# A change to a kernel

A Trainium2 kernel in Tile. Each change is traced through the code before it is run; then its result is given, and at the end why.

## The inputs

From the reference program:

~~~python
D_MODEL = 1024
BATCH = 1
SEQ = 1024
DEPTH = 1
N_HEADS = 8
N_KV_HEADS = 2
HEAD_DIM = 64
ATTN_WIDTH = N_HEADS * HEAD_DIM
CONV_CH = D_MODEL - ATTN_WIDTH
N_IDX_HEADS = 8
IDX_DIM = 64
TOPK_MAX = 256
CONV_K = 31
D_FF = 4 * D_MODEL
ROPE_THETA = 500000.0
Q_BLOCK = 128
EPS = 1e-6
SPLITS = (ATTN_WIDTH, N_KV_HEADS * HEAD_DIM, N_KV_HEADS * HEAD_DIM,
          N_IDX_HEADS * IDX_DIM, IDX_DIM, N_IDX_HEADS, 2 * CONV_CH)
D_IN = ATTN_WIDTH + 4 * N_KV_HEADS * HEAD_DIM // 2 + N_IDX_HEADS * IDX_DIM + IDX_DIM + N_IDX_HEADS + 2 * CONV_CH
kernel_name = "hybrid_dsa_conformer_adaln_layer"
_drawn_inputs = setup_inputs
def setup_inputs(seed: int = 0) -> dict:
    key = jax.random.key(seed)
    ks = jax.random.split(key, 20)
    f32 = jnp.float32
    nrm = lambda k, shp, s: jax.random.normal(k, shp, f32) * s
    x = jax.random.normal(ks[0], (BATCH, SEQ, D_MODEL), f32)
    c = jax.random.normal(ks[1], (BATCH, D_MODEL), f32)
    offset = jax.random.randint(ks[2], (BATCH, 1), 0, 1024, dtype=jnp.int32)
    positions = offset + jnp.arange(SEQ, dtype=jnp.int32)[None, :]
    return {
        "x": x,
        "c": c,
        "positions": positions,
        "w_ada": nrm(ks[3], (DEPTH, D_MODEL, 6 * D_MODEL), 0.5 * D_MODEL ** -0.5),
        "b_ada": nrm(ks[4], (DEPTH, 6 * D_MODEL), 0.01),
        "g_mix": 1.0 + nrm(ks[5], (DEPTH, D_MODEL), 0.02),
        "w_in": nrm(ks[6], (DEPTH, D_MODEL, D_IN), D_MODEL ** -0.5),
        "conv_w": nrm(ks[7], (DEPTH, CONV_K, CONV_CH), CONV_K ** -0.5),
        "conv_b": nrm(ks[8], (DEPTH, CONV_CH), 0.01),
        "conv_norm_g": 1.0 + nrm(ks[9], (DEPTH, CONV_CH), 0.02),
        "conv_norm_b": nrm(ks[10], (DEPTH, CONV_CH), 0.01),
        "w_out": nrm(ks[11], (DEPTH, D_MODEL, D_MODEL), D_MODEL ** -0.5),
        "g_mlp": 1.0 + nrm(ks[12], (DEPTH, D_MODEL), 0.02),
        "w_up": nrm(ks[13], (DEPTH, D_MODEL, D_FF), D_MODEL ** -0.5),
        "w_down": nrm(ks[14], (DEPTH, D_FF, D_MODEL), D_FF ** -0.5),
        "g_final": 1.0 + nrm(ks[15], (D_MODEL,), 0.02),
    }
def setup_inputs(seed=0):
    import zlib
    import numpy as np
    out = dict(_drawn_inputs(seed))
    spreads = {}
    factors = {'b_ada': 3.574,
     'g_mix': 8.0,
     'conv_b': 53.506,
     'conv_norm_g': 108.381,
     'conv_norm_b': 200.0,
     'g_mlp': 17.474,
     'g_final': 21.138}
    for name, (base, spread) in spreads.items():
        noise = np.random.default_rng([zlib.crc32(name.encode()), seed]).standard_normal(out[name].shape)
        drawn = base * np.exp(spread * noise) if base else spread * noise
        out[name] = __import__('jax').numpy.asarray(drawn.astype(out[name].dtype))
    for name, factor in factors.items():
        out[name] = (out[name] * factor).astype(out[name].dtype)
    return out
~~~

## The kernel

This version passes the check below. Parts that the changes do not touch are left out, as marked.

~~~python
from contextlib import ExitStack
from fractions import Fraction
import concourse.bass as bass
import concourse.tile as tile
from concourse import mybir
from concourse._compat import with_exitstack
from concourse.masks import make_identity
FT = mybir.dt.float32
FR = mybir.dt.float32r
BF = mybir.dt.bfloat16
I32 = mybir.dt.int32
U8 = mybir.dt.uint8
AF = mybir.ActivationFunctionType
OP = mybir.AluOpType
S = 1024
D = 1024
KD = D // 128
NB = S // 128
NH = 8
# ... lines 20 to 25 left out
NEG = -3.0e38
EXCL = -1.0e30
# ... lines 28 to 33 left out
C2 = _part(TWO_PI - C1, 21)
C3 = _part(TWO_PI - C1 - C2, 33)
C4 = TWO_PI - C1 - C2 - C3
INV_FREQ = [500000.0 ** (-j / 8.0) for j in range(8)]
@with_exitstack
def layer(ctx, tc, x, c, positions, w_ada, b_ada, g_mix, w_in, conv_w, conv_b,
          conv_norm_g, conv_norm_b, w_out, g_mlp, w_up, w_down, g_final, out, dump=None):
    nc = tc.nc
    V, A, P, T, SP = nc.vector, nc.scalar, nc.gpsimd, nc.tensor, nc.sync
    x, positions = x[0], positions[0]
    w_ada, w_in, conv_w, w_out, w_up, w_down = (a[0] for a in (w_ada, w_in, conv_w, w_out, w_up, w_down))
    out = out[0]
    def dbg(name, ap):
        if dump and name in dump:
            SP.dma_start(dump[name], ap)
    const = ctx.enter_context(tc.tile_pool(name="const", bufs=1))
    wpool = ctx.enter_context(tc.tile_pool(name="wpool", bufs=1))
# ... lines 51 to 58 stand in the diff
        return big.tile([128, 8, 512], FR, name="half", bufs=4)
    def bcast_row(src, off, n):
        return bass.AP(tensor=src.tensor, offset=src.offset + off, ap=[[0, 128], [1, n]])
    def mm3(ps, ah, al, bh, bl, first, last):
        T.matmul(ps, ah, bh, start=first, stop=False)
        T.matmul(ps, ah, bl, start=False, stop=False)
        T.matmul(ps, al, bh, start=False, stop=last)
# ... lines 66 to 73 stand in the diff
        v = raw[:, :nch * cols].rearrange("p (k n) -> p k n", k=nch)
        o = 0
        for s, n in srcs:
            SP.dma_start(v[:, :, o:o + n], s)
            o += n
# ... lines 79 to 88 stand in the diff
    cwT = const.tile([128, 4, CK], FT, name="cwT")
# ... lines 90 to 96 stand in the diff
                    fill=EXCL, base=0, channel_multiplier=1)
    half_c = const.tile([128, 8], FT, name="half_c")
    P.memset(half_c, -0.5)
    cond = const.tile([128, 8], FT, name="cond")
    condb, bada, gmix, gmlp = vT[:, 0:8], vT[:, 8:56], vT[:, 56:64], vT[:, 64:72]
    convb, cng, cnb = vT[:, 72:76], vT[:, 76:80], vT[:, 80:84]
    def rsqrt(dst, ms, tmp, n):
        P.tensor_tensor(dst, ms, half_c[:, :n], op=OP.pow)
        V.tensor_tensor(tmp, ms, dst, op=OP.mult)
# ... lines 106 to 128 stand in the diff
        A.activation(cond, condb, AF.Silu)
        posf = st.tile([8, 128], FT, name="posf")
        V.tensor_copy(posf, posi)
        tq = tp_tile()
        T.transpose(tq[:, 0, :8], posf, ident[:8, :8])
        posT = st.tile([128, 8], FT, name="posT")
        V.tensor_copy(posT, tq[:, 0, :8])
        ang = st.tile([128, NB, 8], FT, name="ang")
        for j in range(8):
            V.tensor_scalar(ang[:, :, j], posT, INV_FREQ[j], None, op0=OP.mult)
        m, mh, ml, rr = (st.tile([128, NB, 8], FT, name=n) for n in ("m", "mh", "ml", "rr"))
        def rint(dst, src, k):
            V.tensor_scalar(dst, src, k, MAGIC, op0=OP.mult, op1=OP.add)
            V.tensor_scalar(dst, dst, MAGIC, None, op0=OP.subtract)
        def take(n, k):
            V.scalar_tensor_tensor(rr, n, -float(k), rr, op0=OP.mult, op1=OP.add)
        rint(m, ang, float(1 / (TWO_PI * 2048)))
        rint(mh, m, 1.0 / 512)
        V.tensor_scalar(mh, mh, 512.0, None, op0=OP.mult)
# ... lines 148 to 154 left out
        take(m, C1)
        take(m, C2)
        take(mh, 2048 * C3)
        take(ml, 2048 * C3)
        take(m, C3 + C4)
        take(mh, 2048 * C4)
        take(ml, 2048 * C4)
        V.tensor_scalar(rr, rr, 3.1415925, -3.1415925, op0=OP.min, op1=OP.max)
        A.activation(sn[:, :, 0:8], rr, AF.Sin)
        A.activation(ml, rr, AF.Abs)
        V.tensor_scalar(ml, ml, -1.0, 1.5707963267948966, op0=OP.mult, op1=OP.add)
        A.activation(cs[:, :, 0:8], ml, AF.Sin)
        V.tensor_copy(sn[:, :, 8:16], sn[:, :, 0:8])
        V.tensor_copy(cs[:, :, 8:16], cs[:, :, 0:8])
        tw = tp_tile()
        for j in range(4):
            T.transpose(tw[:, j, :CK], cwr[:, j * 128:(j + 1) * 128], ident[:CK, :CK])
# ... lines 172 to 178 stand in the diff
            col = slice(g0, g0 + 4)
            V.tensor_scalar(ms[:, col], ms[:, col], 1.0 / D, EPS, op0=OP.mult, op1=OP.add)
            rsqrt(rs[:, col], ms[:, col], tmp1[:, col], 4)
        for b in range(NB):
            V.tensor_scalar(xs[b], xs[b], rs[:, b:b + 1], None, op0=OP.mult)
            for q in range(2):
                t = tp_tile()
                for j in range(4):
                    k = 4 * q + j
                    T.transpose(t[:, j, :], xs[b][:, k * 128:(k + 1) * 128], ident)
# ... lines 189 to 199 stand in the diff
        V.scalar_tensor_tensor(a1, a1, 1.0, gmix, op0=OP.add, op1=OP.mult)
        for hf in range(2):
            hT[hf] = (half_tile(), half_tile())
        for k in range(KD):
            xk = xT[:, k, :]
            V.tensor_scalar(xk, xk, a1[:, k:k + 1], sh1[:, k:k + 1], op0=OP.mult, op1=OP.add)
            for hf in range(2):
                hi, lo = hT[hf]
                A.activation(hi[:, k, :], xk[:, hf * 512:(hf + 1) * 512], AF.Copy)
                (V if (k + hf) % 2 == 0 else P).tensor_tensor(
                    lo[:, k, :], xk[:, hf * 512:(hf + 1) * 512], hi[:, k, :].bitcast(FT), op=OP.subtract)
        for k in range(KD):
            dbg("hT", xT[:, k, :]) if k == 0 else None
    def hblk(b, k, s):
        return hT[b // 4][s][:, k, (b % 4) * 128:(b % 4 + 1) * 128]
    att = ctx.enter_context(ExitStack())
    at = att.enter_context(tc.tile_pool(name="att", bufs=1, reuse_waits="tile"))
    def win(c0, n, k0, nk):
        return w_in[k0 * 128:(k0 + nk) * 128, c0:c0 + n].rearrange("(k p) n -> p k n", p=128)
    kk = [at.tile([128, 4, 192], FT, name="kk", tag="glu", bufs=2) for _ in range(2)]
    vv = at.tile([128, NB, 128], FT, name="vv")
    wi = at.tile([128, NB, 8], FT, name="wi", bufs=1)
    pieces = []
# ... lines 223 to 237 stand in the diff
        cb = cs[:, b0:b0 + nb, :] if nb > 1 else cs[:, b0, None, :].to_broadcast([128, heads, 16])
        sb = sn[:, b0:b0 + nb, :] if nb > 1 else sn[:, b0, None, :].to_broadcast([128, heads, 16])
        V.tensor_tensor(ta, n16, cb, op=OP.mult)
        V.tensor_tensor(tb_, n16, sb, op=OP.mult)
        V.tensor_tensor(n16[:, :, 0:8], ta[:, :, 0:8], tb_[:, :, 8:16], op=OP.subtract)
        V.tensor_tensor(n16[:, :, 8:16], ta[:, :, 8:16], tb_[:, :, 0:8], op=OP.add)
    def rtmp(n):
        return (at.tile([128, 8, 16], FT, name="ra", bufs=1)[:, :n, :],
                at.tile([128, 8, 16], FT, name="rb", bufs=1)[:, :n, :])
    def stack_keys(col, tag):
        hi, lo = (at.tile([128, S], FR, name="keys", tag=tag, bufs=4) for _ in range(2))
        for g0 in (0, 4):
            kt = kk[g0 // 4]
            rope(kt[:, :, col:col + 16], g0, 4, 1, *rtmp(4))
            src = kt[:, :, None, col:col + 64].to_broadcast([128, 4, 2, 64])
            nh = at.tile([128, 4, 2, 64], FR, name="nh", tag="pt", bufs=4)
            nl = at.tile([128, 4, 2, 64], FR, name="nl", tag="pt", bufs=4)
            V.tensor_copy(nh, src)
            V.tensor_tensor(nl, src, nh.bitcast(FT), op=OP.subtract)
            for n, dst in ((nh, hi), (nl, lo)):
                t = tp_tile(FR)
                for i in range(4):
                    T.transpose(t[:, i, :], n[:, i, :, :], identr)
                A.copy(dst[:, g0 * 128:(g0 + 4) * 128], t.bitcast(FT).rearrange("p a b -> p (a b)"))
        return hi, lo
    kih, kil = stack_keys(128, "y")
    ks = [stack_keys(64 * g, "ks") for g in range(2)]
    def split_heads(src, nh):
        qs = at.tile([128, 8, 2, 64], FR, name="qs", bufs=1)
        v = src.rearrange("p (h d) -> p h d", d=64)
        A.activation(qs[:, :nh, 0, :], v, AF.Copy)
        V.tensor_tensor(qs[:, :nh, 1, :], v, qs[:, :nh, 0, :].bitcast(FT), op=OP.subtract)
        qT = []
        for h0 in range(0, nh, 4):
            t = tp_tile(FR)
            for i in range(4):
                T.transpose(t[:, i, :], qs[:, h0 + i, :, :], identr)
            qq = at.tile([128, 4, 128], FR, name="qT", bufs=3)
            (A.copy if h0 == 0 else V.tensor_copy)(qq, t.bitcast(FT))
            qT += [qq[:, i, :] for i in range(4)]
        return qT
    def spans(n):
        return [(0, n)] if n <= 512 else [(0, n // 2), (n // 2, n // 2)]
# ... lines 281 to 317 stand in the diff
        for k0 in (0, 4):
            h, l = load_w([(win(1352 + 128 * j, 128, k0, 4), 128), (win(1864 + 128 * j, 128, k0, 4), 128)], 4, 256)
            w += [(h[:, i, :], l[:, i, :]) for i in range(4)]
        gl = at.tile([128, CK - 1 + S], FT, name="glu", bufs=2)
        glus[j] = gl
        P.memset(gl[:, 0:CK - 1], 0.0)
        for hf in range(2):
            ph, pl = hT[hf]
            pa, pg = mm_tile(), mm_tile()
            for o, p in ((128, pg), (0, pa)):
# ... lines 328 to 334 stand in the diff
        y = at.tile([128, S], FT, name="y", tag="y", bufs=4)
        ych[j] = y
        gl = glus[j]
        V.tensor_scalar(y, gl[:, 0:S], cwT[:, j, 0:1], convb[:, j:j + 1], op0=OP.mult, op1=OP.add)
        for tap in range(1, CK):
            V.scalar_tensor_tensor(y, gl[:, tap:tap + S], cwT[:, j, tap:tap + 1], y, op0=OP.mult, op1=OP.add)
        dbg(f"y{j}", y)
# ... lines 342 to 358 stand in the diff
            T.matmul(ps, ones, acc[:, s * 512:(s + 1) * 512], start=True, stop=True)
            V.tensor_tensor(dst[:, s * 512:(s + 1) * 512], ps, dst[:, s * 512:(s + 1) * 512], op=OP.add)
    def ada_col(part, dst):
        acc = ada_part(part)
        ps = mm_tile(8)
        for k in range(KD):
            T.matmul(ps[:, k:k + 1], acc[:, k * 128:(k + 1) * 128], ones[:, 0:1], start=True, stop=True)
        V.tensor_tensor(dst, ps, bada[:, part * 8:part * 8 + 8], op=OP.add)
    bias = {0: caus[:, 128:256], 1: caus}
    bits = const.tile([128, 8], I32, name="bits")
    flag = const.tile([128, 8], I32, name="flag")
# ... lines 370 to 382 stand in the diff
        V.tensor_scalar(bits[:, cols], flag[:, cols], -(1 << 30), None, op0=OP.bitwise_xor)
        for bit in range(30, -1, -1):
            for b in bs:
                L = (b + 1) * 128
                col = slice(b, b + 1)
                sj = at.tile([128, S], U8, name="sj", bufs=1)[:, :L]
                A.activation(sj, score[b], AF.Sign, bias=bits[:, col].bitcast(FT), accum_out=cnt[:, col])
                V.tensor_scalar(flag[:, col], cnt[:, col], float(2 * TOPK - 1 - L), float(1 << bit),
# ... lines 391 to 396 stand in the diff
            thr = thrs[:, col]
            V.tensor_scalar(thr, bits[:, col].bitcast(FT), -1.0, None, op0=OP.mult)
            count(b, thr, OP.is_gt, cnt)
            V.tensor_scalar(cnt[:, col], cnt[:, col], float(TOPK), 5.9604652e-08, op0=OP.is_ge, op1=OP.mult)
            V.tensor_scalar(thr2[:, col], thr, -1.0, None, op0=OP.mult)
            V.tensor_tensor(thr2[:, col], thr2[:, col], thr, op=OP.max)
            V.scalar_tensor_tensor(thr, thr2[:, col], cnt[:, col], thr, op0=OP.mult, op1=OP.add)
            count(b, thr, OP.is_gt, cnt)
            V.tensor_scalar(cnt[:, col], cnt[:, col], -1.0, float(TOPK), op0=OP.mult, op1=OP.add)
            e = at.tile([128, S], BF, name="e", tag="pt", bufs=4)[:, :L]
            r = at.tile([128, S], FT, name="r", tag="qs", bufs=1)[:, :L]
            V.tensor_scalar(e, score[b], thr, None, op0=OP.is_equal)
            V.tensor_tensor_scan(r, e, e, 0.0, op0=OP.add, op1=OP.bypass)
            V.scalar_tensor_tensor(e, r, cnt[:, col], e, op0=OP.is_gt, op1=OP.mult)
            V.scalar_tensor_tensor(e, score[b], thr, e, op0=OP.is_lt, op1=OP.add)
# ... lines 412 to 425 stand in the diff
            kh, kl = ks[h // 4]
            sb = at.tile([128, S], FT, name="sb", bufs=3)[:, :L]
# ... lines 428 to 434 stand in the diff
                                       op1=OP.max, accum_out=mx[:, i:i + 1])
            if len(sp) == 2:
                V.tensor_tensor(mx[:, 0:1], mx[:, 0:1], mx[:, 1:2], op=OP.max)
            V.tensor_scalar(mx[:, 2:3], mx[:, 0:1], -0.125, None, op0=OP.mult)
            A.activation(sb, sb, AF.Exp, bias=mx[:, 2:3], scale=0.125, accum_out=rsum[:, h:h + 1])
            for i0 in range(0, b + 1, 4):
                ni = min(4, b + 1 - i0)
                t = tp_tile()
                for i in range(ni):
                    T.transpose(t[:, i, :], sb[:, (i0 + i) * 128:(i0 + i + 1) * 128], ident)
                pt = at.tile([128, 4, 128], FT, name="pt", tag="pt", bufs=4)
                A.copy(pt[:, :ni, :], t[:, :ni, :])
                for i in range(ni):
                    T.matmul(po[:, h * 64:(h + 1) * 64], pt[:, i, :],
                             vv[:, i0 + i, 64 * (h // 4):64 * (h // 4) + 64],
                             start=(i0 + i == 0), stop=(i0 + i == b))
        rinv = at.tile([128, 8], FT, name="rinv", bufs=2)
        V.reciprocal(rinv, rsum)
        o = at.tile([128, 512], FT, name="o", tag="qn", bufs=2)
        V.tensor_tensor(o.rearrange("p (h d) -> p h d", d=64), po.rearrange("p (h d) -> p h d", d=64),
                        rinv[:, :, None].to_broadcast([128, 8, 64]), op=OP.mult)
        dbg(f"o{b}", o)
        t = tp_tile()
        for i in range(4):
            T.transpose(t[:, i, :], o[:, i * 128:(i + 1) * 128], ident)
        put(mix[b // 4], slice(0, 4), b, t)
    def put(pair, ks_, b, t):
        hi, lo = pair
        cols = slice((b % 4) * 128, (b % 4 + 1) * 128)
        A.copy(hi[:, ks_, cols], t)
        V.tensor_tensor(lo[:, ks_, cols], t, hi[:, ks_, cols].bitcast(FT), op=OP.subtract)
    def conv_norm(b):
        t = tp_tile()
        for j in range(4):
            T.transpose(t[:, j, :], ych[j][:, b * 128:(b + 1) * 128], ident)
        st6 = at.tile([128, 6], FT, name="st6", bufs=2)
        mv = at.tile([128, 4], FT, name="mv", bufs=2)
        V.bn_stats(st6, t.rearrange("p a b -> p (a b)"))
        V.bn_aggr(mv[:, 0:2], st6)
        V.tensor_scalar(mv[:, 1:2], mv[:, 1:2], EPS, None, op0=OP.add)
        rsqrt(mv[:, 2:3], mv[:, 1:2], mv[:, 3:4], 1)
        yn = at.tile([128, 4, 128], FT, name="yn", tag="qn", bufs=2)
        V.tensor_scalar(yn, t, mv[:, 0:1], mv[:, 2:3], op0=OP.subtract, op1=OP.mult)
        t = tp_tile()
        ys = at.tile([128, 4, 128], FT, name="ys", tag="pt", bufs=4)
        for j in range(4):
# ... lines 481 to 524 stand in the diff
        mh_, ml_ = mix[hf]
        x2 = {}
        for b in range(4):
            x2[b] = at.tile([128, D], FT, name="x2", tag="y", bufs=4)
            SP.dma_start(x2[b], x[(4 * hf + b) * 128:(4 * hf + b + 1) * 128, :])
        for n0 in range(4):
            w = []
            for k0 in (0, 4):
                h, l = load_w([(w_out[k0 * 128:(k0 + 4) * 128, n0 * 256:(n0 + 1) * 256]
                                .rearrange("(k p) n -> p k n", p=128), 256)], 4, 256)
                w += [(h[:, i, :], l[:, i, :]) for i in range(4)]
            cols = slice(n0 * 256, (n0 + 1) * 256)
            for b in range(4):
                ps = mm_tile(256)
                for k in range(KD):
                    mm3(ps, mh_[:, k, b * 128:(b + 1) * 128], ml_[:, k, b * 128:(b + 1) * 128], *w[k],
                        k == 0, k == KD - 1)
                tm = at.tile([128, 256], FT, name="tm2", tag="pt", bufs=4)
                V.tensor_tensor(tm, ps, gt1[:, cols], op=OP.mult)
                V.tensor_tensor(x2[b][:, cols], x2[b][:, cols], tm, op=OP.add)
        h2T[hf] = (half_tile(), half_tile())
        for b in range(4):
            bb = 4 * hf + b
            SP.dma_start(x2_d[bb * 128:(bb + 1) * 128, :], x2[b])
            dbg(f"x2{bb}", x2[b])
            jk = at.tile([128, S], U8, name="sj", bufs=1)
            q4 = at.tile([128, 4], FT, name="q4", bufs=2)
            A.activation(jk, x2[b], AF.Square, accum_out=q4[:, 0:1])
            V.tensor_scalar(q4[:, 1:2], q4[:, 0:1], 1.0 / D, EPS, op0=OP.mult, op1=OP.add)
            rsqrt(q4[:, 2:3], q4[:, 1:2], q4[:, 3:4], 1)
            V.tensor_scalar(x2[b], x2[b], q4[:, 2:3], None, op0=OP.mult)
            for q in range(2):
                t = tp_tile()
                hr = at.tile([128, 4, 128], FT, name="hr", tag="pt", bufs=4)
                for j in range(4):
                    k = 4 * q + j
                    T.transpose(t[:, j, :], x2[b][:, k * 128:(k + 1) * 128], ident)
# ... lines 562 to 578 stand in the diff
        w = []
        for k0 in (0, 4):
            h, l = load_w([(w_up[k0 * 128:(k0 + 4) * 128, f0:f0 + 256].rearrange("(k p) n -> p k n", p=128), 256)],
                          4, 256)
            w += [(h[:, i, :], l[:, i, :]) for i in range(4)]
        uh, ul, wd = {}, {}, {}
        for fc in range(2):
            uh[fc] = ml_.tile([128, S], FR, name="uh", bufs=3)
# ... lines 587 to 598 stand in the diff
                A.copy(uh[fc][:, cols], rl)
                V.tensor_tensor(ul[fc][:, cols], rl, uh[fc][:, cols].bitcast(FT), op=OP.subtract)
# ... lines 601 to 606 stand in the diff
                cols = slice(s * 512, (s + 1) * 512)
                for fc in range(2):
                    r = slice(b * 128, (b + 1) * 128)
                    mm3(ps, uh[fc][:, r], ul[fc][:, r], wd[fc][0][:, cols], wd[fc][1][:, cols], fc == 0, fc == 1)
                if fg == 0:
                    A.copy(acc[b][:, cols], ps)
                else:
                    V.tensor_tensor(acc[b][:, cols], ps, acc[b][:, cols], op=OP.add)
            if fg == NG - 1:
                xr = ml_.tile([128, D], FT, name="xr", bufs=2)
                SP.dma_start(xr, x2_d[b * 128:(b + 1) * 128, :])
                V.tensor_tensor(acc[b], acc[b], gt2, op=OP.mult)
                V.tensor_tensor(acc[b], acc[b], xr, op=OP.add)
                q4 = ml_.tile([128, 4], FT, name="q4", bufs=2)
                A.activation(xr, acc[b], AF.Square, accum_out=q4[:, 0:1])
                V.tensor_scalar(q4[:, 1:2], q4[:, 0:1], 1.0 / D, EPS, op0=OP.mult, op1=OP.add)
                rsqrt(q4[:, 2:3], q4[:, 1:2], q4[:, 3:4], 1)
                V.scalar_tensor_tensor(acc[b], acc[b], q4[:, 2:3], gfin, op0=OP.mult, op1=OP.mult)
                SP.dma_start(out[b * 128:(b + 1) * 128, :], acc[b])
_INS = ["x", "c", "positions", "w_ada", "b_ada", "g_mix", "w_in", "conv_w", "conv_b", "conv_norm_g",
        "conv_norm_b", "w_out", "g_mlp", "w_up", "w_down", "g_final"]
def kernel(**inputs):
# ... lines 629 to 637 left out
    args.append(nc.dram_tensor("out_0_dram", (1, S, D), FT, kind="ExternalOutput").ap())
# ... lines 639 to 642 left out
~~~

## The check

Each version is built for the chip and then run in the instruction-level simulator with its race detector on. The run must end, and the outputs must be finite and agree with the reference within bounds. A version can fail by a data race, a semaphore race, a deadlock, NaN or inf, wrong values, a read of memory that it has not written, or a refusal by the build. The simulator fills memory that was never written with NaN and refuses most reads of bytes that still belong to an earlier tile. Tile gives a tile its slot at its first write; tiles of one tag take their slots in the order in which the code first writes them, while other ready work may be reordered; a deadlock over slots is found when the kernel is built. The race detector takes semaphore waits and drains, with what follows from them, as order. Queue order serves between TensorE's matmuls and transposes, except in the row-tile case below; on another engine it does not order a compute instruction's write after an earlier compute instruction's read, whatever the distance. It also counts as data races, when nothing orders them, two engines on one PSUM bank and 32-partition quadrant, reads included; two matmuls from different row tiles of one tiling mode into one bank and quadrant; and two Pool instructions in which different Q7 cores both read or both write the same 16 partitions, the cores being counted from each operand's start partition. A wait on an engine's compute instruction covers its earlier compute instructions. Most reads of SBUF or PSUM bytes last written under another tensor's name are refused, padding included.

## Change 1, to the kernel above

~~~diff
--- before.py
+++ after.py
@@ -51,8 +51,10 @@
     big = ctx.enter_context(tc.tile_pool(name="big", bufs=1))
     dram = ctx.enter_context(tc.tile_pool(name="dram", bufs=1, space=bass.MemoryType.DRAM))
     psum = ctx.enter_context(tc.tile_pool(name="psum", bufs=1, space=bass.MemoryType.PSUM))
-    def mm_tile(n=512, dt=FT):
-        return psum.tile([128, n], dt, name="mm", bufs=5)
+    def mm_tile(n=512):
+        return psum.tile([128, n], FT, name="mm", bufs=3)
+    def mc_tile(n=512):
+        return psum.tile([128, n], FT, name="mc", bufs=2)
     def tp_tile(dt=FT):
         return psum.tile([128, 4, 128], dt, name="tp", bufs=2)
     def half_tile():
@@ -66,8 +68,9 @@
     def split_w(raw, n, lo_engine=None):
         hi = wpool.tile([128, 1024], FR, name="whi", bufs=4)
         lo = wpool.tile([128, 1024], FR, name="wlo", bufs=4)
-        A.activation(hi[:, :n], raw[:, :n], AF.Copy)
-        (lo_engine or P).tensor_tensor(lo[:, :n], raw[:, :n], hi[:, :n].bitcast(FT), op=OP.subtract)
+        with tc.high_priority(offset=3000):
+            A.activation(hi[:, :n], raw[:, :n], AF.Copy)
+            (lo_engine or P).tensor_tensor(lo[:, :n], raw[:, :n], hi[:, :n].bitcast(FT), op=OP.subtract)
         return hi, lo
     def load_w(srcs, nch, cols, lo_engine=None):
         raw = wpool.tile([128, 1024], FT, name="wraw", bufs=2)
@@ -79,10 +82,8 @@
         hi, lo = split_w(raw, nch * cols, lo_engine)
         return (hi[:, :nch * cols].rearrange("p (k n) -> p k n", k=nch),
                 lo[:, :nch * cols].rearrange("p (k n) -> p k n", k=nch))
-    ident = const.tile([128, 128], FT, name="ident")
-    make_identity(nc, ident)
     identr = const.tile([128, 128], FR, name="identr")
-    V.tensor_copy(identr, ident)
+    ident = identr.bitcast(FT)
     ones = const.tile([128, 128], FT, name="ones")
     P.memset(ones, 1.0)
     vT = const.tile([128, 84], FT, name="vT")
@@ -90,7 +91,6 @@
     cs = const.tile([128, NB, 16], FT, name="cs")
     sn = const.tile([128, NB, 16], FT, name="sn")
     modT = const.tile([128, 32], FT, name="modT")
-    gt1 = const.tile([128, D], FT, name="gt1", tag="row", bufs=1)
     caus = const.tile([128, 256], BF, name="caus")
     P.memset(caus, 0.0)
     P.affine_select(caus[:, 128:256], caus[:, 128:256], pattern=[[-1, 128]], compare_op=OP.is_ge,
@@ -106,23 +106,27 @@
         V.tensor_tensor(tmp, tmp, dst, op=OP.mult)
         V.tensor_scalar(tmp, tmp, -0.5, 1.5, op0=OP.mult, op1=OP.add)
         V.tensor_tensor(dst, dst, tmp, op=OP.mult)
+    q_d = dram.tile([S, 512], FT, name="q_d")
+    qi_d = dram.tile([S, 512], FT, name="qi_d")
+    x2_d = dram.tile([S, D], FT, name="x2_d")
     hT = {}
     with tc.tile_pool(name="start", bufs=1, reuse_waits="tile") as st:
+        idf = st.tile([128, 128], FT, name="idf")
+        make_identity(nc, idf)
+        V.tensor_copy(identr, idf)
         rows = st.tile([84, 128], FT, name="rows")
         cwr = st.tile([CK, CCH], FT, name="cwr")
         posi = st.tile([8, 128], I32, name="posi")
-        xs = [st.tile([128, D], FT, name="xs", bufs=4) for _ in range(NB)]
+        xs = [st.tile([128, D], FT, name="xs", bufs=8) for _ in range(NB)]
         SP.dma_start(rows[0:8], c.rearrange("o (k p) -> (o k) p", p=128))
         SP.dma_start(posi, positions.rearrange("(k p) -> k p", p=128))
-        for b in range(4):
+        for b in range(NB):
             SP.dma_start(xs[b], x[b * 128:(b + 1) * 128, :])
         r0 = 8
         for a, n in ((b_ada, 48), (g_mix, 8), (g_mlp, 8), (conv_b, 4), (conv_norm_g, 4), (conv_norm_b, 4)):
             A.dma_start(rows[r0:r0 + n], a.rearrange("o (k p) -> (o k) p", p=128))
             r0 += n
         A.dma_start(cwr, conv_w)
-        for b in range(4, NB):
-            SP.dma_start(xs[b], x[b * 128:(b + 1) * 128, :])
         tv = tp_tile()
         T.transpose(tv[:, 0, :84], rows, ident[:84, :84])
         V.tensor_copy(vT, tv[:, 0, :84])
@@ -172,7 +176,7 @@
         V.tensor_copy(cwT, tw[:, :, :CK])
         xT = st.tile([128, KD, S], FT, name="xT")
         ms, rs, tmp1 = (st.tile([128, 8], FT, name=n) for n in ("ms", "rs", "tmp1"))
-        junk = st.tile([128, D], BF, name="junk")
+        junk = st.tile([128, D], U8, name="junk")
         for b in range(NB):
             A.activation(junk, xs[b], AF.Square, accum_out=ms[:, b:b + 1])
         for g0 in (0, 4):
@@ -189,11 +193,13 @@
                 (V.tensor_copy if q else A.copy)(xT[:, 4 * q:4 * q + 4, b * 128:(b + 1) * 128], t)
         pa = mm_tile()
         for k in range(KD):
-            wa = st.tile([128, 2 * D], FT, name="wa", bufs=4)
-            A.dma_start(wa, w_ada[k * 128:(k + 1) * 128, 0:2 * D])
-            for j in range(16):
-                T.matmul(pa[:, j:j + 1], wa[:, j * 128:(j + 1) * 128], cond[:, k:k + 1],
-                         start=(k == 0 and j == 0), stop=(k == KD - 1 and j == 15), skip_group_check=True)
+            for part in range(2):
+                wa = st.tile([128, D], FT, name="wa", bufs=6)
+                SP.dma_start(wa, w_ada[k * 128:(k + 1) * 128, part * D:(part + 1) * D])
+                for i in range(8):
+                    j = 8 * part + i
+                    T.matmul(pa[:, j:j + 1], wa[:, i * 128:(i + 1) * 128], cond[:, k:k + 1],
+                             start=(k == 0 and j == 0), stop=(k == KD - 1 and j == 15), skip_group_check=True)
         V.tensor_tensor(modT[:, 0:16], pa[:, 0:16], bada[:, 0:16], op=OP.add)
         sh1 = modT[:, 0:8]
         a1 = modT[:, 8:16]
@@ -223,15 +229,16 @@
     for k0, nk in ((0, 3), (3, 3), (6, 2)):
         h, l = load_w([(win(512, 256, k0, nk), 256), (win(1280, 72, k0, nk), 72)], nk, 328, V if k0 < 6 else P)
         pieces += [(h[:, i, :], l[:, i, :]) for i in range(nk)]
-    for g0 in (0, 4):
-        ps = [mm_tile(328) for _ in range(4)]
+    for g0, gn in ((0, 3), (3, 3), (6, 2)):
+        ps = [mm_tile(328) for _ in range(gn)]
         for k in range(KD):
-            for i in range(4):
+            for i in range(gn):
                 mm3(ps[i], hblk(g0 + i, k, 0), hblk(g0 + i, k, 1), *pieces[k], k == 0, k == KD - 1)
-        for i in range(4):
-            A.copy(kk[g0 // 4][:, i, 0:128], ps[i][:, 0:128])
+        for i in range(gn):
+            kt = kk[(g0 + i) // 4][:, (g0 + i) % 4, :]
+            A.copy(kt[:, 0:128], ps[i][:, 0:128])
             V.tensor_copy(vv[:, g0 + i, :], ps[i][:, 128:256])
-            A.copy(kk[g0 // 4][:, i, 128:192], ps[i][:, 256:320])
+            A.copy(kt[:, 128:192], ps[i][:, 256:320])
             V.tensor_scalar(wi[:, g0 + i, :], ps[i][:, 320:328], float(NH ** -0.5), None, op0=OP.mult)
     def rope(v3, b0, nb, heads, ta, tb_):
         n16 = v3
@@ -281,37 +288,41 @@
     order = [7, 6, 5, 4, 3, 2]
     score = {b: at.tile([128, S], FT, name="sb", bufs=3)[:, :(b + 1) * 128] if b > 5 else
              at.tile([128, (b + 1) * 128], FT, name=f"score{b}") for b in order}
-    for g in range(2):
-        w = []
-        for k0 in (0, 4):
-            h, l = load_w([(win(768 + 256 * g, 256, k0, 4), 256)], 4, 256)
-            w += [(h[:, i, :], l[:, i, :]) for i in range(4)]
-        for b in order:
-            ps = mm_tile(256)
-            for k in range(KD):
-                mm3(ps, hblk(b, k, 0), hblk(b, k, 1), *w[k], k == 0, k == KD - 1)
-            qn = at.tile([128, 512], FT, name="qn", bufs=2)[:, :256]
-            A.copy(qn, ps)
-            rope(qn.rearrange("p (h d) -> p h d", d=64)[:, :, 0:16], b, 1, 4, *rtmp(4))
-            qT = split_heads(qn, 4)
-            for i in range(4):
-                wcol = wi[:, b, 4 * g + i:4 * g + i + 1]
-                for s0, n in spans((b + 1) * 128):
-                    ps = mm_tile(n)
-                    T.matmul(ps, qT[i], kih[:, s0:s0 + n], start=True, stop=False)
-                    T.matmul(ps, qT[i], kil[:, s0:s0 + n], start=False, stop=True)
-                    rl = at.tile([128, 512], FT, name="rl", tag="pt", bufs=4)[:, :n]
-                    A.activation(rl, ps, AF.Relu, scale=0.125)
-                    sc = score[b][:, s0:s0 + n]
-                    if g == 0 and i == 0:
-                        V.tensor_scalar(sc, rl, wcol, None, op0=OP.mult)
-                    else:
-                        V.scalar_tensor_tensor(sc, rl, wcol, sc, op0=OP.mult, op1=OP.add)
-            if g == 1:
-                d = score[b][:, b * 128:(b + 1) * 128]
-                P.affine_select(d, d, pattern=[[-1, 128]], compare_op=OP.is_ge, fill=NEG, base=0,
-                                channel_multiplier=1)
-                dbg(f"score{b}", score[b])
+    def proj_heads(c0, blocks, dst):
+        for g in range(2):
+            w = []
+            for k0 in (0, 4):
+                h, l = load_w([(win(c0 + 256 * g, 256, k0, 4), 256)], 4, 256)
+                w += [(h[:, i, :], l[:, i, :]) for i in range(4)]
+            for b in blocks:
+                ps = mm_tile(256)
+                for k in range(KD):
+                    mm3(ps, hblk(b, k, 0), hblk(b, k, 1), *w[k], k == 0, k == KD - 1)
+                qe = at.tile([128, 512], FT, name="qe", tag="fe", bufs=2)[:, :256]
+                A.copy(qe, ps)
+                rope(qe.rearrange("p (h d) -> p h d", d=64)[:, :, 0:16], b, 1, 4, *rtmp(4))
+                SP.dma_start(dst[b * 128:(b + 1) * 128, 256 * g:256 * g + 256], qe)
+    def load_heads(src, b):
+        qn = at.tile([128, 512], FT, name="qn", bufs=2)
+        SP.dma_start(qn, src[b * 128:(b + 1) * 128, :])
+        return split_heads(qn, 8)
+    def index_scores(b):
+        qT = load_heads(qi_d, b)
+        for h in range(NH):
+            for s0, n in spans((b + 1) * 128):
+                ps = mc_tile(n)
+                T.matmul(ps, qT[h], kih[:, s0:s0 + n], start=True, stop=False)
+                T.matmul(ps, qT[h], kil[:, s0:s0 + n], start=False, stop=True)
+                rl = at.tile([128, 512], FT, name="rl", tag="pt", bufs=4)[:, :n]
+                A.activation(rl, ps, AF.Relu, scale=0.125)
+                sc = score[b][:, s0:s0 + n]
+                if h == 0:
+                    V.tensor_scalar(sc, rl, wi[:, b, h:h + 1], None, op0=OP.mult)
+                else:
+                    V.scalar_tensor_tensor(sc, rl, wi[:, b, h:h + 1], sc, op0=OP.mult, op1=OP.add)
+        d = score[b][:, b * 128:(b + 1) * 128]
+        P.affine_select(d, d, pattern=[[-1, 128]], compare_op=OP.is_ge, fill=NEG, base=0, channel_multiplier=1)
+        dbg(f"score{b}", score[b])
     ych, glus = {}, {}
     def glu_chunk(j):
         w = []
@@ -328,7 +339,7 @@
                 for k in range(KD):
                     h, l = w[k]
                     mm3(p, h[:, o:o + 128], l[:, o:o + 128], ph[:, k, :], pl[:, k, :], k == 0, k == KD - 1)
-            sg = at.tile([128, 512], FT, name="sg", tag="pt", bufs=4)
+            sg = at.tile([128, 512], FT, name="sg", tag="fe", bufs=2)
             A.activation(sg, pg, AF.Sigmoid)
             V.tensor_tensor(gl[:, CK - 1 + hf * 512:CK - 1 + (hf + 1) * 512], pa, sg, op=OP.mult)
     def conv_chunk(j):
@@ -342,17 +353,14 @@
     def ada_part(part):
         acc = at.tile([128, D], FT, name="acc", tag="y", bufs=4)
         for k in range(KD):
-            wa = wpool.tile([128, D], FT, name="wraw", bufs=2)
+            wa = acc if k == 0 else at.tile([128, D], FT, name="wa", tag="y" if k % 2 else "sb",
+                                            bufs=4 if k % 2 else 3)
             SP.dma_start(wa, w_ada[k * 128:(k + 1) * 128, part * D:(part + 1) * D])
-            if k == 0:
-                P.tensor_scalar(acc, wa, cond[:, 0:1], None, op0=OP.mult)
-            else:
-                tm = at.tile([128, D], FT, name="tm", tag="y", bufs=4)
-                P.tensor_scalar(tm, wa, cond[:, k:k + 1], None, op0=OP.mult)
-                P.tensor_tensor(acc, acc, tm, op=OP.add)
+            P.tensor_scalar(wa, wa, cond[:, k:k + 1], None, op0=OP.mult)
+            if k:
+                P.tensor_tensor(acc, acc, wa, op=OP.add)
         return acc
-    def ada_row(part, dst, pool, tag):
-        acc = ada_part(part)
+    def ada_row(part, dst, acc):
         SP.dma_start(dst, bcast_row(b_ada, part * D, D))
         for s in range(2):
             ps = mm_tile()
@@ -370,13 +378,13 @@
     cnt = const.tile([128, 8], FT, name="cnt")
     thrs = const.tile([128, 8], FT, name="thrs")
     thr2 = const.tile([128, 8], FT, name="thr2")
-    def topk(bs):
+    def count(b, thr, op, dst):
+        jk = at.tile([128, S], U8, name="jk", bufs=1)[:, :(b + 1) * 128]
+        V.tensor_scalar(jk, score[b], thr, 0.0, op0=op, op1=OP.add, accum_out=dst[:, b:b + 1])
+    def search(bs):
         n = len(bs)
         c0 = bs[-1]
         cols = slice(c0, c0 + n)
-        def count(b, thr, op, dst):
-            jk = at.tile([128, S], U8, name="jk", bufs=1)[:, :(b + 1) * 128]
-            V.tensor_scalar(jk, score[b], thr, 0.0, op0=op, op1=OP.add, accum_out=dst[:, b:b + 1])
         for b in bs:
             count(b, 0.0, OP.is_ge, cnt)
         V.tensor_scalar(flag[:, cols], cnt[:, cols], float(TOPK), -1.0, op0=OP.is_lt, op1=OP.mult)
@@ -391,6 +399,7 @@
                                 op0=OP.is_lt, op1=OP.mult)
                 V.scalar_tensor_tensor(bits[:, col], bits[:, col], (1 << (bit - 1)) if bit else 0, flag[:, col],
                                        op0=OP.bitwise_xor, op1=OP.bitwise_xor)
+    def select(bs):
         for b in bs:
             L = (b + 1) * 128
             col = slice(b, b + 1)
@@ -412,14 +421,10 @@
             bt = at.tile([128, L], BF, name=f"bias{b}") if b > 5 else score[b].bitcast(BF)[:, :L]
             V.tensor_scalar(bt, e, EXCL, None, op0=OP.mult)
             bias[b] = bt
-    q_d = dram.tile([S, 512], FT, name="q_d")
-    x2_d = dram.tile([S, D], FT, name="x2_d")
     mix = {}
     def attention(b):
         L = (b + 1) * 128
-        qn = at.tile([128, 512], FT, name="qn", bufs=2)
-        SP.dma_start(qn, q_d[b * 128:(b + 1) * 128, :])
-        qT = split_heads(qn, 8)
+        qT = load_heads(q_d, b)
         po = psum.tile([128, 512], FT, name="po")
         rsum = at.tile([128, 8], FT, name="rsum", bufs=2)
         for h in range(NH):
@@ -428,7 +433,7 @@
             mx = at.tile([128, 4], FT, name="mx", bufs=4)
             sp = spans(L)
             for i, (s0, n) in enumerate(sp):
-                ps = mm_tile(n)
+                ps = mc_tile(n)
                 T.matmul(ps, qT[h], kh[:, s0:s0 + n], start=True, stop=False)
                 T.matmul(ps, qT[h], kl[:, s0:s0 + n], start=False, stop=True)
                 V.tensor_tensor_reduce(sb[:, s0:s0 + n], ps, bias[b][:, s0:s0 + n], 1.0, NEG, op0=OP.add,
@@ -481,44 +486,37 @@
             T.transpose(t[:, j, :], yn[:, j, :], ident)
             A.activation(ys[:, j, :], t[:, j, :], AF.Silu, bias=cnb[:, j:j + 1], scale=cng[:, j:j + 1])
         put(mix[b // 4], slice(4, 8), b, ys)
-    def q_proj():
-        for g in range(2):
-            w = []
-            for k0 in (0, 4):
-                h, l = load_w([(win(256 * g, 256, k0, 4), 256)], 4, 256)
-                w += [(h[:, i, :], l[:, i, :]) for i in range(4)]
-            for b in range(NB):
-                ps = mm_tile(256)
-                for k in range(KD):
-                    mm3(ps, hblk(b, k, 0), hblk(b, k, 1), *w[k], k == 0, k == KD - 1)
-                qn = at.tile([128, 512], FT, name="qn", bufs=2)[:, :256]
-                A.copy(qn, ps)
-                rope(qn.rearrange("p (h d) -> p h d", d=64)[:, :, 0:16], b, 1, 4, *rtmp(4))
-                SP.dma_start(q_d[b * 128:(b + 1) * 128, 256 * g:256 * g + 256], qn)
+    sh2, a2 = modT[:, 16:24], modT[:, 24:32]
+    proj_heads(768, order, qi_d)
+    for b in order:
+        index_scores(b)
     glu_chunk(0)
+    search([7, 6])
+    acc_g = ada_part(2)
+    ada_col(3, sh2)
+    ada_col(4, a2)
+    V.scalar_tensor_tensor(a2, a2, 1.0, gmlp, op0=OP.add, op1=OP.mult)
+    conv_chunk(0)
     glu_chunk(1)
-    q_proj()
-    topk([7, 6])
-    conv_chunk(0)
     conv_chunk(1)
     glu_chunk(2)
     glu_chunk(3)
-    topk([5, 4])
-    topk([3, 2])
-    ada_row(2, gt1, const, "row")
-    ada_col(3, modT[:, 16:24])
-    ada_col(4, modT[:, 24:32])
-    sh2, a2 = modT[:, 16:24], modT[:, 24:32]
-    V.scalar_tensor_tensor(a2, a2, 1.0, gmlp, op0=OP.add, op1=OP.mult)
+    proj_heads(0, [7, 6, 5, 4, 3, 2, 1, 0], q_d)
+    select([7, 6])
+    search([5, 4])
+    mix[1] = (half_tile(), half_tile())
+    attention(7)
+    attention(6)
+    select([5, 4])
+    search([3, 2])
+    attention(5)
+    attention(4)
     conv_chunk(2)
     conv_chunk(3)
-    mix[1] = (half_tile(), half_tile())
-    for b in (7, 6, 5, 4):
-        attention(b)
-    for b in (7, 6, 5, 4):
-        conv_norm(b)
+    gt1 = at.tile([128, D], FT, name="gt1", tag="glu", bufs=2)
+    ada_row(2, gt1, acc_g)
     mix[0] = (half_tile(), half_tile())
-    for b in (3, 2, 1, 0):
+    for b in (7, 6, 5, 4, 3, 2, 1, 0):
         conv_norm(b)
     h2T = {}
     def out_proj(hf):
@@ -562,17 +560,27 @@
                     A.activation(hr[:, j, :], t[:, j, :], AF.Identity, bias=sh2[:, k:k + 1],
                                  scale=a2[:, k:k + 1])
                 put(h2T[hf], slice(4 * q, 4 * q + 4), bb, hr)
+    select([3, 2])
     out_proj(1)
     for b in (3, 2, 1, 0):
         attention(b)
     out_proj(0)
-    gt2 = const.tile([128, D], FT, name="gt2", tag="row", bufs=1)
-    ada_row(5, gt2, const, "row")
     att.close()
     ml_ = ctx.enter_context(tc.tile_pool(name="mlp", bufs=1, reuse_waits="tile"))
     gfin = ml_.tile([128, D], FT, name="gfin")
     SP.dma_start(gfin, bcast_row(g_final, 0, D))
     acc = {b: ml_.tile([128, D], FT, name=f"acc{b}") for b in range(NB)}
+    gt2 = ml_.tile([128, D], FT, name="gt2")
+    def gate2():
+        acc2 = ml_.tile([128, D], FT, name="acc2")
+        for k in range(KD):
+            wa = ml_.tile([128, D], FT, name="wa", tag="xr", bufs=2)
+            SP.dma_start(wa, w_ada[k * 128:(k + 1) * 128, 5 * D:6 * D])
+            if k:
+                V.scalar_tensor_tensor(acc2, wa, cond[:, k:k + 1], acc2, op0=OP.mult, op1=OP.add)
+            else:
+                V.tensor_scalar(acc2, wa, cond[:, 0:1], None, op0=OP.mult)
+        ada_row(5, gt2, acc2)
     NG = F_FF // 256
     for fg in range(NG):
         f0 = fg * 256
@@ -587,12 +595,12 @@
             ul[fc] = ml_.tile([128, S], FR, name="ul", bufs=3)
             for hf in (1, 0):
                 hh, hl = h2T[hf]
-                ps = mm_tile()
+                ps = mc_tile()
                 for k in range(KD):
                     wh, wl = w[k]
                     mm3(ps, wh[:, fc * 128:(fc + 1) * 128], wl[:, fc * 128:(fc + 1) * 128], hh[:, k, :], hl[:, k, :],
                         k == 0, k == KD - 1)
-                rl = ml_.tile([128, 512], FT, name="rl", bufs=3)
+                rl = ml_.tile([128, 512], FT, name="rl", bufs=2)
                 A.activation(rl, ps, AF.Relu)
                 V.tensor_tensor(rl, rl, rl, op=OP.mult)
                 cols = slice(hf * 512, (hf + 1) * 512)
@@ -601,6 +609,8 @@
         for fc in range(2):
             h, l = load_w([(w_down[f0 + fc * 128:f0 + (fc + 1) * 128, None, :], 1024)], 1, 1024)
             wd[fc] = (h[:, 0, :], l[:, 0, :])
+        if fg == 3:
+            gate2()
         for b in (4, 5, 6, 7, 0, 1, 2, 3):
             for s in range(2):
                 ps = mm_tile()
~~~

### Trace

1. Hunks in order, without judgement.
- PSUM tag `mm` goes from 5 to 3 slots, and a new tag `mc` gets 2.
- `split_w` is wrapped in `tc.high_priority(offset=3000)`.
- `ident` becomes a bitcast view of `identr`, filled from `idf`. `gt1` leaves `const`.
- The DRAM tiles move up and `qi_d` is new.
- Start pool: `xs` has 8 slots, `junk` is U8, `wa` is [128, 1024] with 6 slots, loaded from SP.
- The key/value projection runs in groups of 3, 3, 2.
- `proj_heads`, `load_heads` and `index_scores` replace the fused index loop. `sg` and `qe` use the new tag `fe`.
- `ada_part` scales in place, over tags `y` and `sb`. `ada_row` takes `acc`.
- `topk` splits into `search` and `select`. The main order is rewritten, with `gt1` in tag `glu`.
- `gt2` moves to the MLP pool with `gate2`, and MLP `rl` drops to 2 slots.

2. PSUM banks: `mm` 3 + `mc` 2 + `tp` 2 + `po` 1 = 8, which is exactly the 8 banks per partition that the Trainium skill gives. The projection holds `gn` = 3 tiles, then 3, then 2. `glu_chunk` holds two, `pg` written first. No site holds four `mm` tiles at once.

3. Start-phase space, per partition.
- Const: 512 (`identr`) + 512 (`ones`) + about 352 + 496 + 512 + 512 + 128 + 512 + 7·32 = about 3,760.
- `wpool`: 10 slots of 4,096 = 40,960. `big`: 4·16,384 = 65,536.
- Start: `idf`, `rows`, `posi`, `posf` 2,048; `cwr` 2,048; `xs` 32,768; `xT` 32,768; `wa` 24,576; `junk` 1,024; angle tiles and small columns about 1,408. That makes 96,640.
- Total is about 206,896, against about 208 KiB. It fits by about 6 KB; the left-out lines 148 to 154 cannot be summed.

4. Attention-phase space. The change adds `fe` (2·2,048 = 4,096). Const gives back `ident` 512 and the `row` slot 4,096. `gt1` (4,096) is smaller than the `glu` tile (1054·4 = 4,216), so that tag does not grow. Net use falls by 512 bytes. MLP pool: acc 32,768, `gfin`, `gt2`, `acc2` 12,288, `xr` 8,192, `uh`/`ul` 24,576, `rl` 4,096, `q4` 64: 81,984, below the roughly 102,700 that remain.

5. Identity. `V.tensor_copy(identr, idf)` stands before the first `T.transpose(..., ident[:84, :84])`. The view names the bytes of `identr`, and 0 and 1 survive the fp32r copy. The later uses do not touch `idf`, so closing the start pool takes nothing from them.

6. Ada matmuls. k=0, part=0, i=0 gives j=0 with `start`, clearing the bits of the bank. Columns 1 to 15 then overwrite under clear bits. k=4, part=1, i=3 gives j=11 and adds. k=7, part=1, i=7 gives j=15 with `stop`. Weight slice `i*128` of part `part` equals the old slice `j*128`.

7. Key blocks: g0=0 writes `kk[0]` 0..2. g0=3 writes `kk[0]` 3 and `kk[1]` 0, 1. g0=6 writes `kk[1]` 2, 3. All eight are written before `stack_keys`. The three `whi` pieces stay live in 4 slots.

8. DRAM round trip. `proj_heads(768, order, qi_d)` writes rows of blocks 7..2, columns 0:256 and then 256:512. `index_scores` reads exactly blocks 7..2, all 512 columns. A later DMA needs the completion of the earlier one; both go through the tile `qi_d`, whose accesses Tile orders with semaphores. `q_d` gets all eight blocks before `attention(7)`. Nothing unwritten is read.

9. Index arithmetic. `split_heads(qn, 8)` makes two `qT` tiles out of 3 slots, giving `qT[0..7]`. h=0 initialises `score`, h=1..7 accumulate with `wi[:, b, h]`, the same order as 4·g+i. The mask follows h=7.

10. `ada_part` in place: k=0 loads `acc` and scales it. k=1 uses tag `y`, k=2 tag `sb`, k=7 tag `y`. Each is DMA-written, scaled on Pool, then added. While `score[7]` and `score[6]` hold two `sb` slots, k=2, 4, 6 rotate through the third. `kih` and `kil` are last read in `index_scores(2)`, earlier in the code. Pool operands all start at partition 0, so each core stays on its own 16 partitions.

11. Tag `y` at its fullest: can `conv_chunk(3)` get a slot? `acc_g` stays live until `ada_row(2, gt1, acc_g)`, which is coded after `conv_chunk(3)`. `ych[0]`, `ych[1]`, `ych[2]` take the other three and live until `conv_norm`. So `ych[3]` is a fifth tile for four slots, and it needs an operation that stands later in the code.

12. Is that a cycle? The last readers of `acc_g` are `T.matmul(ps, ones, acc[:, ...])` for s=0 and 1. They need `acc_g`, `ones` and two of three `mm` slots. Earlier `mm` users are the start-phase ada matmuls, the projections, `ada_col` and the GLU chunks; attention uses `mc`. None of them needs `ych[3]`. The adds into `gt1` need a `glu` slot, freed by `conv_chunk(2)`, but the release of `acc_g` does not need those adds. The matmuls are therefore ready work that may be placed before the blocked write. They run, `acc_g` is released, and `ych[3]` gets its slot. No cycle closes.

13. Tag `glu`: `kk0`, `kk1`, then glu 0, 1. glu 2 follows `conv_chunk(0)`, glu 3 follows `conv_chunk(1)`, and `gt1` follows `conv_chunk(2)`. Its readers in `out_proj` precede `att.close()`. Tag `half`: all matmul readers of `hT` (the key/value projection, glu 0..3, both `proj_heads` calls) precede `mix[1]`. `mix` takes four slots, and `h2T[1]` takes those freed by the matmuls of `out_proj(1)`.

14. `search`/`select`: the printed body of `select` uses `col` per block and no local of `search`. Columns 6:8, 4:6 and 2:4 are disjoint. `select([5, 4])` precedes `attention(5)`, `select([3, 2])` precedes `attention(3)`, and blocks 1 and 0 use `caus`.

15. `gate2` runs at fg=3 of 16, and `gt2` is first read at fg=15. `wa` shares tag `xr` and is finished by then. Its Vector operands are SBUF fp32 with a [128,1] scalar. Squares into U8 `junk` are discarded; only `accum_out` is used. `high_priority` reorders only ready work, with dependencies kept.

16. Weighing. No wrong index, missing writer or unordered access was found. The riskiest place is `ych[3]` against `acc_g`, closed by the independent matmuls of `ada_row`; if the build could not place them early, a slot deadlock would come first. Start-phase space is the second risk. The forecast is a pass.

Verdict before the run: it passes the check (chance of passing: 77 in 100).

### Result

The version deadlocked.

~~~text
DeadlockException: Deadlock detected!
Tile wa_8461 (needed by I-8462, InstDMACopy from kernel.py::578) is waiting for a slot of tag 'xr' of pool 'mlp' (bufs=2); all of that tag's slots are held by wa_8455, wa_8458.
Tile acc2_8454 (needed by I-8457, InstTensorScalarPtr from kernel.py::582) is waiting for a slot of tag 'acc2' (without tag= or offset=, a tile's tag is its name) of pool 'mlp' (bufs=1); all of that tag's slots are held by acc2_7471.
Tile uh_8688 (needed by I-8718, InstTensorCopy from kernel.py::607) is waiting for a slot of tag 'uh' (without tag= or offset=, a tile's tag is its name) of pool 'mlp' (bufs=3); all of that tag's slots are held by uh_8318, uh_8380, uh_8626.
Tile whi_8892 (needed by I-8894, InstActivation from kernel.py::72) is waiting for a slot of tag 'whi' (without tag= or offset=, a tile's tag is its name) of pool 'wpool' (bufs=4); all of that tag's slots are held by whi_8444, whi_8450, whi_8752, whi_8758.
Tile wraw_9026 (needed by I-9027, InstDMACopy from kernel.py::80) is waiting for a slot of tag 'wraw' (without tag= or offset=, a tile's tag is its name) of pool 'wpool' (bufs=2); all of that tag's slots are held by wraw_8890, wraw_8896.
If the tiles on a line above must be live at the same time, raise bufs= for their tag or give some of them another tag.
  line 649, in kernel: with tile.TileContext(nc) as tc:
~~~

## Trying a fix

The second line of the message is the root. `acc2_8454` wants the only slot of tag `acc2` in pool `mlp`, held by `acc2_7471`. `gate2` runs once, at fg=3, so the holder is another tile: `acc[2]`, which `name=f"acc{b}"` also names `acc2`. Without `tag=` or `offset=` the name is the tag. `acc[2]` lives until its output store at fg=15, whose value needs `gt2`, which needs the new tile: a cycle. `wa_8455` and `wa_8458` hold `xr` because their multiplies cannot write it. The two `mm` tiles of `ada_row` follow it, and the down-projection tiles come after those in tag order, so `uh`, `whi` and `wraw` jam too. Change 1 set this off with `name="acc2"`. The repair must give the gate accumulator its own tag; no other printed name in `mlp` collides so.

~~~diff
--- before.py
+++ after.py
@@ -573,5 +573,5 @@
     gt2 = ml_.tile([128, D], FT, name="gt2")
     def gate2():
-        acc2 = ml_.tile([128, D], FT, name="acc2")
+        acc2 = ml_.tile([128, D], FT, name="gacc")
         for k in range(KD):
             wa = ml_.tile([128, D], FT, name="wa", tag="xr", bufs=2)
~~~

Tag `gacc` has one tile and one slot, so the first multiply of `gate2` can write, the `wa` tiles rotate through `xr`, and the two `mm` tiles of `ada_row` are filled and released. The pool really grows by 4,096 bytes now, to 81,984, a sum that step 4 already took as separate and that stays below about 102,700. A race or wrong values hidden behind the build failure remain possible, but no such fault is found in the printed code, so a pass is likely. Chance of passing: 85 in 100.

The patched version passed the check.

The run confirms that the shared tag was the only fault the check met; the patched version was not run on a chip. The patch cures the fault: the `gate2` accumulator has its own slot, and no order is added. It gives up no part of the change and costs 4,096 bytes per partition in the MLP pool. The try's "must give the gate accumulator its own tag" is too strict: as the message says, raising `bufs=` for tag `acc2` to 2 is another way to give both tiles a slot.

## Why change 1 failed

The deciding rule comes from the message: without `tag=` or `offset=`, a tile's tag is its name. A formatted name counts as it reads after formatting, and the pool's `bufs=1` then allows one live tile for it.

Before the change, `ada_row(5, gt2, const, "row")` stood ahead of `att.close()`, and `ada_part` took its accumulator from tag `y` of the attention pool. No tile of the MLP pool could meet it.

On a chip. The build stops while the instructions are being ordered, so no program exists and nothing reaches a chip.

The trace in hindsight. Step 15 is where the failure was missed. It checked that "`gt2` is first read at fg=15" and that the operands are legal, but never asked which slot the accumulator takes. Its statement that `wa` "is finished by then" is false for the failing version, where the first `wa` tiles are never released.

Step 4 carries the same assumption. It counts "acc 32,768" and then `acc2` within 12,288, as if the tile had its own 4,096 bytes. The failing version's sum is 77,888; the 81,984 of step 4 fits the patched version.

Writing out `f"acc{b}"` for b = 2 beside `name="acc2"` would have shown the clash before the run.

Steps 11 and 12 closed a different slot risk, `ych[3]` against `acc_g`. Those lines stand unchanged in the patched version, so that conclusion held. Step 16 ranked that place the riskiest and so looked at the wrong tag.

To carry over. When a change adds a tile without `tag=` or `offset=`, compare its name with every tag of that pool, whether given by `tag=` or taken from a name, with formatted names such as `f"acc{b}"` written out. On a match, count the tiles that hold slots of the tag when the new one is first written. If they fill its `bufs`, check whether the release of a slot depends on the new tile.
